# A change to a kernel

A Trainium2 kernel in raw Bass. Each change is traced through the code before it is run; then its result is given, and at the end why.

## The inputs

From the reference program:

~~~python
D_MODEL = 1024
BATCH = 1
SEQ = 512
DEPTH = 2
N_MIXERS = 2
N_HYENA = (DEPTH + 1) // 2
N_RWKV = DEPTH // 2
RMS_EPS = 1e-6
HY_ORDER = 2
HY_N_PROJ = HY_ORDER + 1
HY_SHORT_CONV = 3
HY_EMB = 33
HY_BANDS = (HY_EMB - 1) // 2
HY_FILTER_WIDTH = 64
HY_DECAY_TARGET = 1e-2
HY_FAST_DECAY_PCT = 0.3
HY_SLOW_DECAY_PCT = 1.5
RW_HEAD = 64
RW_HEADS = D_MODEL // RW_HEAD
RW_DECAY_LORA = 64
RW_ICLR_LORA = 64
RW_VRES_LORA = 32
RW_GATE_LORA = 128
RW_GN_EPS = RW_HEAD * 1e-5
RW_N_LERP = 6
D_FF = ((8 * D_MODEL // 3 + 255) // 256) * 256
FFN_CONV = 3
_first_inputs = first_inputs
_narrow_inputs = first_inputs
DEPTH_2 = 1
MLA_HEADS = 4
QK_NOPE_DIM = 64
QK_ROPE_DIM = 32
V_HEAD_DIM = 64
Q_RANK = D_MODEL // 4
KV_RANK = D_MODEL // 8
ROPE_BASE = 10000.0
Q_BLOCK = 128
SG_GROUPS = 4
SG_WIDTH = D_MODEL // 4
SG_CHUNK = 128
CONV_WIDTH = D_MODEL // 4
CONV_K = 3
POOL_WINDOWS = (2, 4, 8, 16)
POOL_WIDTH = D_MODEL // 4
POOL_GROUP = POOL_WIDTH // 4
N_BRANCH = 4
EPS = 1e-6
N_MOD = 6
def setup_inputs(seed=0):
    out = dict(first_inputs(seed))
    for name, value in second_inputs(seed + 1).items():
        if name != "x":
            out[name + "_2"] = value
    for name, value in third_inputs(seed + 2).items():
        if name != "x":
            out[name + "_3"] = value
    return out
def setup_inputs(seed=0):
    import zlib
    import numpy as np
    out = dict(_drawn_inputs(seed))
    spreads = {}
    factors = {'gate_b_2': 3.44,
     'b_dw_3': 5.614,
     'g_conv_ln_3': 3.853,
     'b_conv_ln_3': 3.636,
     'g_out_attn_3': 3.644,
     'g_out_conv_3': 3.742,
     'g_norm2_3': 2.696}
    for name, (base, spread) in spreads.items():
        noise = np.random.default_rng([zlib.crc32(name.encode()), seed]).standard_normal(out[name].shape)
        drawn = base * np.exp(spread * noise) if base else spread * noise
        out[name] = jnp.asarray(drawn.astype(out[name].dtype))
    for name, factor in factors.items():
        out[name] = (out[name] * factor).astype(out[name].dtype)
    return out
~~~

## The kernel

This version passes the check below. Parts that the changes do not touch are left out, as marked.

~~~python
from contextlib import ExitStack, nullcontext
import numpy as np
import concourse.bass as bass
from concourse import mybir
F32 = mybir.dt.float32
F32R = mybir.dt.float32r
I32 = mybir.dt.int32
ACT = mybir.ActivationFunctionType
ALU = mybir.AluOpType
AX = mybir.AxisListType
P = 128
S = 512
D = 1024
DT = D // P
# ... lines 15 to 17 left out
RING = 4
AHEAD = 3
SLAB = 1024
# ... lines 21 to 29 left out
HY_EMB, HY_W = 33, 64
# ... lines 31 to 61 left out
STREAM = [
# ... lines 63 to 66 left out
    ("up1", 2 * F1T, 1, 2 * F1T), ("down1", 8, 3, 24),
    ("in2", 16, 1, 16), ("gate2a", 16, 1, 16), ("br2_2", 8, 0, 2), ("br2_3", 8, 0, 2), ("gate2b", 16, 1, 16),
    ("br2_0", 8, 0, 2), ("br2_1", 8, 0, 2), ("out2", 8, 1, 8),
    ("ff1a_2", F2T // 2, 1, F2T // 2), ("ff2a_2", 8, 2, 16), ("ff1b_2", F2T // 2, 1, F2T // 2), ("ff2b_2", 8, 2, 16),
    ("in3a", 7, 1, 7), ("in3b", 14, 1, 14), ("v3", 4, 0, 4), ("out3", 8, 1, 8),
# ... lines 72 to 78 stand in the diff
        self.name, self.tiles, self.per_tile, self.slabs = name, tiles, per_tile, slabs
        self.slab0, self.tile0, self.shared0 = slab0, tile0, shared0
        self.split0 = self.run_end = None
STAGE = {}
NSLAB = _tile = _shared = 0
for _name, _n, _s, _all in STREAM:
    STAGE[_name] = Stage(_name, _n, _s, _all, NSLAB, _tile, _shared)
# ... lines 86 to 89 left out
for _run in SPLIT:
    for _name in _run:
        STAGE[_name].split0, STAGE[_name].run_end = _split, STAGE[_run[-1]].slab0 + STAGE[_run[-1]].slabs
        _split += STAGE[_name].slabs
# ... lines 94 to 117 left out
class Tile:
    def __init__(self, st, j, it, body):
        self.st, self.j, self.it, self.body = st, j, it, body
        self.idx = j if it is None else it * body + j
        self.bank = (st.tile0 + j) % BANKS
    def ready(self):
        v = self.st.slab0 + (self.j + 1) * self.st.per_tile
# ... lines 125 to 128 left out
def loop_tiles(eng, st, steps=None, body=8):
    full = st.tiles // body if st.per_tile and st.tiles >= 2 * body else 0
    peel = st.tiles - full * body if full else 0
    for j in range(peel):
        yield Tile(st, j, None, body)
    if full:
        if steps:
            steps.restart()
        with eng.Fori(0, full) as it:
            for j in range(peel, peel + body):
                yield Tile(st, j, it, body)
            if steps:
                steps.restart()
    else:
        for j in range(st.tiles):
            yield Tile(st, j, None, body)
def build(nc, d, out):
    ctx = ExitStack()
    with ctx:
# ... lines 148 to 154 left out
        with nc.sbuf_tensor("w_high", [P, RING, SLAB], F32R) as w_high:
            pass
        scratch = sb("scratch", [P, RING, SLAB])
        def in_arena(*tensors):
            with ExitStack() as place:
                return [place.enter_context(nc.sbuf_tensor(n, [P, tiles, S], F32R)) for n, tiles in tensors]
# ... lines 161 to 167 left out
        _, H3_high, _, H3_low = in_arena(("gap4", 21), ("in3_high", DT), ("gap7", 24), ("in3_low", DT))
        _, mask2, _, sel3, _, mask3 = in_arena(("gap9", 30), ("mask2", 1), ("gap10", 4), ("sel3", 3), ("gap11", 10), ("mask3", 1))
        EYE, CAUSAL, CHUNKED = slice(0, P), slice(P, 2 * P), slice(2 * P, 2 * P + 64)
# ... lines 171 to 173 left out
        arena = sb("arena", [P, NT, S])
        with nc.sbuf_tensor("w_low", [P, RING, SLAB], F32R) as w_low:
            pass
        ring = sb("ring", [P, RING, SLAB])
        X = sb("X", [P, DT, S])
        with nc.sbuf_tensor("h_low", [P, DT, S], F32R) as h_low:
            pass
        H = sb("H", [P, DT, S])
# ... lines 182 to 184 left out
        gp = ctx.enter_context(nc.psum_tensor("gp", [P, BANKS, S], F32))
# ... lines 186 to 188 left out
        def const(name, lo=0, hi=None):
            w = dict(CONSTS)[name]
            return cst[:, COFF[name] + lo:COFF[name] + (w if hi is None else hi)]
        ident, ones, bones = const("ident"), const("ones"), const("bones")
        landed = [sem(f"landed{i}") for i in range(RING)]
        slab_done = sem("slab_done")
# ... lines 195 to 206 left out
        def slab_wait(pe, slab, it=None, per_it=0):
            v = 16 * (slab // RING + 1)
            pe.wait_ge(landed[slab % RING], v if it is None else it * (16 * per_it // RING) + v)
        def bank_wait(pe, t):
            if t.it is not None or t.st.tile0 + t.j >= BANKS:
                pe.wait_ge(drained[t.bank], t.bank_uses())
        def stream_pe(pe, name, rhs, ksizes=None, width=P, before=None, body=8):
            st = STAGE[name]
            kt = ksizes or [DT] * st.per_tile
            for t in loop_tiles(pe, st, None, body):
                if before:
                    before(t)
                bank_wait(pe, t)
                k = 0
                for s, n in enumerate(kt):
                    slab = st.slab0 + t.j * st.per_tile + s
                    slab_wait(pe, slab, t.it, t.body * st.per_tile)
                    for i in range(n):
                        last = nc.tensor.matmul(gp[0:width, t.bank, :], ring[:, slab % RING, i * P:i * P + width],
                                                rhs(k, t), start=(k == 0), stop=(k == sum(kt) - 1))
                        k += 1
                    last.then_inc(slab_done, 1)
        high_ready, low_ready = sem("high_ready"), sem("low_ready")
        def split_act(act, slab, st, it=None, per_it=0):
            v = 16 * (slab // RING + 1)
            act.wait_ge(landed[slab % RING], v if it is None else it * (16 * per_it // RING) + v)
            nc.scalar.activation(w_high[:, slab % RING, :], ring[:, slab % RING, :], ACT.Copy).then_inc(high_ready, 1)
        def split_first_act(act, name, lo=0, hi=AHEAD):
            st = STAGE[name]
            for s in range(lo, hi):
                split_act(act, st.slab0 + s, st)
        def split_ahead_act(act, t):
            st, per = t.st, t.st.per_tile
            for s in range(per):
                slab = st.slab0 + t.j * per + s
                if t.it is None and slab + AHEAD >= st.run_end:
                    continue
                split_act(act, slab + AHEAD, st, t.it, t.body * per)
# ... lines 245 to 247 left out
        def split_pool(pool, g, run, lo=0, hi=None):
            st = STAGE[run[0]]
            n = (sum(STAGE[name].slabs for name in run) if hi is None else hi) - lo
            slab0, split0, body = st.slab0 + lo, st.split0 + lo, 8
            def low(slab, count):
                pool.wait_ge(high_ready, count)
                nc.gpsimd.tensor_tensor(w_low[:, slab % RING, :], ring[:, slab % RING, :], w_high[:, slab % RING, :],
                                        ALU.subtract).then_inc(low_ready, 1)
            if n >= body:
                with pool.Fori(0, n // body) as it:
                    for j in range(body):
                        low(slab0 + j, it * body + (split0 + j + 1))
            for j in range(n // body * body, n):
                low(slab0 + j, split0 + j + 1)
        def split_pe(pe, name, high, low, ksizes=None, before=None, body=8, beside=None, between=None, opening=0):
            st = STAGE[name]
            kt = ksizes or [DT] * st.per_tile
            def low_wait(t, s):
                j = t.j * st.per_tile + s
                pe.wait_ge(low_ready, st.split0 + j + 1 if t.it is None else
                           t.it * (t.body * st.per_tile) + (st.split0 + j + 1))
            def passes(t, s, i, k):
                if between:
                    between(t.j, k)
                slab, w = st.slab0 + t.j * st.per_tile + s, slice(i * P, (i + 1) * P)
                for q, (wt, x) in enumerate(((w_high, high), (w_high, low), (w_low, high))):
                    last = nc.tensor.matmul(gp[:, t.bank, :], wt[:, slab % RING, w], x(k), start=(k == 0 and q == 0),
                                            stop=(k == sum(kt) - 1 and q == 2))
                return last
            def opened(tiles):
                for k in range(DT):
                    before(k)
                    for t in tiles:
                        if k == 0:
                            bank_wait(pe, t)
                            low_wait(t, 0)
                        last = passes(t, 0, k, k)
                        if k == DT - 1:
                            last.then_inc(slab_done, 1)
            if opening:
                opened([Tile(st, j, None, body) for j in range(opening)])
            for t in loop_tiles(pe, st, None, body):
# ... lines 290 to 293 left out
                bank_wait(pe, t)
                k = 0
                for s, n in enumerate(kt):
# ... lines 297 to 302 left out
                    last.then_inc(slab_done, 1)
# ... lines 304 to 306 left out
        def high_act(act, a, high, shift=None, keep=False):
            for k in range(DT):
# ... lines 309 to 311 left out
                if keep:
                    a(nc.scalar.activation(H[:, k, :], H[:, k, :], ACT.Identity, bias=bias))
                if bias is None or keep:
                    nc.scalar.activation(high(k), H[:, k, :], ACT.Copy).then_inc(h_high, 1)
                else:
                    nc.scalar.activation(high(k), H[:, k, :], ACT.Identity, bias=bias).then_inc(h_high, 1)
        def split_h_dve(dve, v, high, low, make, shift=None):
            def lower(k):
                dve.wait_ge(h_high, n_dve.high + k + 1)
                if shift is None:
                    nc.vector.tensor_tensor(low(k), H[:, k, :], high(k).bitcast(F32), ALU.subtract).then_inc(h_ready, 1)
                else:
                    nc.vector.scalar_tensor_tensor(out=low(k), in0=H[:, k, :], scalar=pcol("b_ada3", shift * DT + k),
# ... lines 325 to 334 left out
        def split_norm_dve(dve, v, gain, parts, g0=0):
# ... lines 336 to 338 left out
            split_h_dve(dve, v, tiles_of(parts), tiles_of(parts, DT), lambda k: nc.vector.scalar_tensor_tensor(
                out=H[:, k, :], in0=X[:, k, :], scalar=pcol(gain, g0 + k), in1=root[:], op0=ALU.mult, op1=ALU.mult))
# ... lines 341 to 376 left out
        def inverse_root(act, a, scale, eps, bank=0, into=None):
# ... lines 378 to 397 left out
        def consume_wait(eng, t):
            st = t.st
            if st.per_tile:
                eng.wait_ge(slab_done, t.ready())
            elif t.j < st.tiles - 1:
                eng.wait_ge(shared_done, st.shared0 + t.j + 1)
            else:
                eng.wait_ge(slab_done, st.slab0 + st.slabs)
        def shared_tile_done(t, last):
            if t.j < t.st.tiles - 1:
                last.then_inc(shared_done, 1)
# ... lines 409 to 535 left out
        u_ready, ut_psum, ut_ready = sem("u_ready"), sem("ut_psum"), sem("ut_ready")
# ... lines 537 to 550 left out
        def kdft_wait(eng, n):
            if n % 2:
                eng.wait_ge(slab_done, STAGE["hy_kdft"].slab0 + n // 2 + 1)
            else:
                eng.wait_ge(dft_ready, n // 2 + 1)
        def udft_wait(eng, n):
            if n % 4 == 3:
                eng.wait_ge(slab_done, STAGE["hy_udft"].slab0 + n // 4 + 1)
            else:
                eng.wait_ge(dft_ready, 2 + n // 4 * 3 + n % 4 + 1)
        def hyena_pe(pe):
            split_x = h_parts_before(pe)
            def beside(j):
# ... lines 564 to 566 left out
                if 3 <= j <= 5:
# ... lines 568 to 572 left out
                    rows = HY_EMB if i == 0 else HY_W
# ... lines 574 to 601 left out
            for j in range(2):
                slot = (st.slab0 + j) % RING
                slab_wait(pe, st.slab0 + j)
                for c in range(2):
# ... lines 606 to 616 left out
                    last.then_inc(slab_done if c else dft_ready, 1)
            st = STAGE["hy_udft"]
            for j in range(4):
                slot = (st.slab0 + j // 2) % RING
                slab_wait(pe, st.slab0 + j // 2)
                for c in range(2):
# ... lines 623 to 628 left out
                    for q in range(2):
                        for tk in range(2):
                            lo = (j % 2) * 512 + (2 * q + tk) * P
# ... lines 632 to 634 left out
                    last.then_inc(slab_done if n % 4 == 3 else dft_ready, 1)
            st = STAGE["hy_idft"]
            for s in range(2):
                slab_wait(pe, st.slab0 + s)
            pe.wait_ge(spec_read, K_READ + 8)
            for t in loop_tiles(pe, st):
                bank_wait(pe, t)
                for s, base in enumerate((hYR, hYI)):
# ... lines 643 to 649 left out
                    if t.j == st.tiles - 1:
                        last.then_inc(slab_done, 1)
# ... lines 652 to 726 left out
        def hyena_dve(dve, v):
# ... lines 728 to 777 left out
            for n in range(4):
                j, c = n // 2, n % 2
                ps = (aux, gp)[c]
                for q, base in enumerate((hKR, hKI)):
# ... lines 782 to 784 left out
                    lo = arena[:, base + 2 * (j + 2) + c, :]
# ... lines 786 to 839 left out
        ADA_HEAD, ADA_LOOP = 4, 20
# ... lines 841 to 958 left out
        HEADS = (LO, HI)
# ... lines 960 to 1020 left out
        def quarter_mm(out, lhsT, rhs, rows, cols, start=True):
# ... lines 1022 to 1024 left out
        def rwkv_pe(pe):
# ... lines 1026 to 1035 left out
            for t in loop_tiles(pe, st):
                bank_wait(pe, t)
                slab_wait(pe, st.slab0 + t.j)
# ... lines 1039 to 1042 left out
                last.then_inc(slab_done, 1)
# ... lines 1044 to 1058 left out
            def values(p, bank):
                for j in range(NCH // 2):
                    last = nc.tensor.transpose(bank[:, j * P:(j + 1) * P], arena[:, wV + p, j * P:(j + 1) * P], ident)
                last.then_inc(rw_vtok, 1)
# ... lines 1063 to 1068 left out
            for name in ("rw_a2", "rw_w2"):
                st = STAGE[name]
                slab_wait(pe, st.slab0)
                slot = st.slab0 % RING
                for t in loop_tiles(pe, st):
                    bank_wait(pe, t)
# ... lines 1075 to 1079 left out
                    if t.j == st.tiles - 1:
                        last.then_inc(slab_done, 1)
# ... lines 1082 to 1120 left out
            def inverse(it):
                for d in DIRS:
                    pe.wait_ge(rw_mb, n2(it, d))
                with pe.Fori(0, LOOPED) as lv:
                    for d in DIRS:
# ... lines 1126 to 1129 left out
                        for j, p, h in TILES:
                            out = aux[HEADS[h], 2 * (1 - d) + p, cs(j)]
                            rows = HEADS[side_of(d, p)]
# ... lines 1133 to 1274 left out
            slab_wait(pe, st.slab0)
            pe.wait_ge(rw_gn, DT)
            for t in loop_tiles(pe, st):
                if t.j < 4:
                    scales(4 + t.j)
                bank_wait(pe, t)
# ... lines 1281 to 1284 left out
                if t.j == st.tiles - 1:
                    last.then_inc(slab_done, 1)
# ... lines 1287 to 1374 left out
        def rwkv_pool(pool, g):
            split_pool(pool, g, ("rw_r", "rw_k", "rw_v"))
            pool.wait_ge(slab_done, STAGE["rw_a2"].slab0 + 1)
# ... lines 1378 to 1416 left out
        def rwkv_dve(dve, v):
# ... lines 1418 to 1432 left out
            for m in range(1, len(MIX)):
                if m >= 2:
                    st = STAGE[MIX_STAGE[m - 2]]
                    dve.wait_ge(slab_done, st.slab0 + (m - 1 if m - 2 < 3 else st.slabs))
# ... lines 1437 to 1508 left out
            dve.wait_ge(slab_done, STAGE["rw_w2"].slab0 + 1)
# ... lines 1510 to 1741 left out
        def attention_pe(pe, A, beside=None):
            def score(i):
# ... lines 1744 to 1749 left out
                lo, m = u.mask
                nc.tensor.matmul(gp[:, n % A.banks, lo:u.nk], A.eye, m, start=False, stop=True,
                                 skip_group_check=True).then_inc(at_score, 1)
            def values(i):
                u, n = A.units[i], A.u0 + i
                pe.wait_ge(at_pt, n + 1)
                for b in range(u.nk // P):
                    last = nc.tensor.matmul(u.out, u.v(b), A.pt(n)[:, b * P:(b + 1) * P],
                                            start=(b == 0), stop=(b == u.nk // P - 1))
                last.then_inc(at_pv, 1)
# ... lines 1760 to 1884 left out
        def two_pool(pool, g):
            split_pool(pool, g, ("in2", "gate2a"), 0, AHEAD)
            pool.wait_ge(slab_done, STAGE["in2"].slab0)
# ... lines 1888 to 1891 left out
            split_pool(pool, g, ("gate2b",))
            ffn2_pool(pool, g, 2)
        def two_pe(pe):
# ... lines 1895 to 1914 left out
            def branch(b):
                pe.wait_ge((mla_out, sg_out, conv_out, pool_out)[b], 2)
                st = STAGE[f"br2_{b}"]
                for t in loop_tiles(pe, st):
                    bank_wait(pe, t)
                    for k in range(2):
                        slab = st.slab0 + k
                        if t.j == 0:
                            slab_wait(pe, slab)
                        last = nc.tensor.matmul(gp[:, t.bank, :], ring[:, slab % RING, t.j * P:(t.j + 1) * P],
                                                arena[:, bOUT + 2 * b + k, :], start=(k == 0), stop=(k == 1))
                        if t.j == st.tiles - 1:
                            last.then_inc(slab_done, 1)
                    shared_tile_done(t, last)
# ... lines 1929 to 1937 left out
            for g in range(4):
                rows = slice((g % 2) * 64, (g % 2) * 64 + 64)
                nc.tensor.matmul(aux[rows, g // 2, :].rearrange("p (n t) -> p n t", n=4), ones[0:1, 0:64],
                                 SGB[:, g * P:(g + 1) * P].unsqueeze(1).broadcast_to((1, 4, P)), start=True, stop=False,
                                 skip_group_check=True)
                for n in range(4):
                    last = nc.tensor.matmul(aux[rows, g // 2, n * P:(n + 1) * P],
# ... lines 1945 to 1981 left out
            stream_pe(pe, "out2", lambda k, t: H[:, k, :])
# ... lines 1983 to 2009 left out
        def two_act(act, a):
# ... lines 2011 to 2074 left out
            post_norm_act(act, a, "out2", o_ready, "ff1a_2")
# ... lines 2076 to 2078 left out
            copy_act(act, a, "ff2a_2", arena_tiles(0), done=o_ready)
            ffn2_relu_act(act, a, 2, 1)
            squares_beside_act(act, a, "ff2b_2", arena_tiles(0), arena_tiles(8), lambda k: act.wait_ge(o_sum, k + 1))
            norm_act(act, a, 0, None, None, None, 1.0 / D)
        def trig_dve(v, step):
# ... lines 2084 to 2088 left out
            elif step == 1:
                reduce_angle(v, nc.vector, s, t)
                v(nc.vector.tensor_copy(c, ang))
            elif step == 2:
# ... lines 2093 to 2099 left out
        def two_dve(dve, v):
# ... lines 2101 to 2159 left out
            def gated(b):
                for t in loop_tiles(dve, STAGE[f"br2_{b}"]):
                    g, m = arena[:, bG + (b % 2) * DT + t.j, :], H[:, t.j, :]
# ... lines 2163 to 2196 left out
            for t in loop_tiles(dve, STAGE["ff2b_2"], v):
# ... lines 2198 to 2206 left out
        dCA, dCG, dIQ, dIK, dQ, dK, dV, dAT, dCV = 0, 4, 8, 12, 13, 17, 21, 25, 29
# ... lines 2208 to 2213 left out
        IW_ROWS = arena[:, 44, :]
        TOP8 = arena[:, 45, 64:72]
        CNT = arena[:, 45, 72:73]
        padded = lambda lo: arena[:, lo:lo + 2, :].rearrange("p a b -> p (a b)")[:, 0:CONVK - 1 + S]
# ... lines 2218 to 2227 stand in the diff
        tap = lambda i, k: pcol("w_dw3", i * CONVK + k)
        TAPPED = arena[:, 61, :]
        hsq = lambda i: arena[:, 31 + i % 2, :]
        HST = arena[:, 50, 0:4 * 2 * AH]
        HQ = HST.rearrange("p (b g h) -> p b g h", g=2, h=AH)[:, :, 0, :]
        hst = lambda b, h: HST[:, b * 2 * AH + h:b * 2 * AH + h + 1]
# ... lines 2234 to 2240 stand in the diff
        in3_ready, iw_ready, iw_psum = sem("in3_ready"), sem("iw_ready"), f_dec
        hd_back, hd_root, hd_normed = f_pre, f_arg, f_sin
        ro_psum, ro_ready = f_k, f_kread
        cv_tap, cv_used, cv_pad, cv_own, hd_sq = u_ready, ut_psum, ut_ready, y_terms, yspec
        ix_psum, ix_relu, ix_used, sel_ready = sem("ix_psum"), sem("ix_relu"), sem("ix_used"), sem("sel_ready")
        dsa_out, an_ready, cl_ready, cn_ready = (sem(x) for x in "dsa_out an_ready cl_ready cn_ready".split())
        half = lambda h: slice((h % 2) * 64, (h % 2) * 64 + 64)
# ... lines 2248 to 2250 left out
        q_cols = lambda qb: slice(qb * P, (qb + 1) * P)
        score_banks = lambda i: slice(2 * (i % 2), 2 * (i % 2) + 2)
# ... lines 2253 to 2266 left out
        IW_AT = ((3, 0), (4, 0))
        IN3A_TURN = {(4, 6): 0, (5, 3): 1, (6, 0): 2, (6, 5): 3}
        IN3B_TURN = {(0, 3): 4, (11, 0): 5, (11, 1): 6, (11, 2): 7, (13, 0): 8, (13, 3): 9, (13, 6): 10}
        IN3B_INDEX = {(1, 3): (0, 1, 2), (1, 5): (3,), (1, 6): (4,), (1, 7): (5,), (2, 0): (6,), (2, 1): (7,),
# ... lines 2271 to 2279 stand in the diff
        cv_quad, cv_prod = f_comb, hy_ready
# ... lines 2281 to 2287 stand in the diff
            pool.dma_start(ROTS, d["rots"]).then_inc(rot_in, 16)
            split_pool(pool, g, run, AHEAD, 11)
            g(nc.gpsimd.memset(POOL_PAD[:, 0:CONVK - 1], 0.0))
            def product(i, pad):
# ... lines 2292 to 2294 left out
            for s in range(11, 21):
                split_pool(pool, g, run, s, s + 1)
                if s == 11:
                    product(0, POOL_PAD)
                    g(nc.gpsimd.tensor_scalar(y, POOL_PAD[:, CONVK - 1:], tap(0, CONVK - 1), pcol("b_dw3", 0),
                                              ALU.mult, ALU.add))
                else:
                    k = s - 12
# ... lines 2303 to 2320 stand in the diff
                    g.go(nc.gpsimd.tensor_tensor(arena[:, at_, :].rearrange("p (n c) -> p n c", c=GROUP),
                                                 EYE32.unsqueeze(1).broadcast_to((P, 16, GROUP)),
                                                 w.unsqueeze(2).broadcast_to((P, 16, GROUP)), ALU.mult))
                g.tell(cv_quad)
            for m in range(len(TAPS)):
# ... lines 2326 to 2328 left out
                nc.gpsimd.tensor_tensor(y, y, TAP(m), ALU.add).then_inc(cv_used, 1)
# ... lines 2330 to 2347 left out
        def three_pe(pe):
            norm_pe(pe, DT, Hk)
            constants_pe(3)
            def index_weights():
                for k in range(DT):
                    g, w = k % 4, POFF["iw3"] + k * AH
                    last = nc.tensor.matmul(aux[g * GROUP:(g + 1) * GROUP, 1, :], par[:, w:w + GROUP], H[:, k, :],
# ... lines 2355 to 2365 left out
            def turn(n):
                if n == 0:
                    pe.wait_ge(iw_ready, 2)
                pe.wait_ge(in3_ready, in3_at(ROTATED[n]))
                if n == 5:
                    pe.wait_ge(ix_relu, 2 * AH)
                if n >= 3:
                    pe.wait_ge(ro_ready, n - 2)
                nc.tensor.matmul(ro_bank(n), const("perm_dsa"), arena[:, ROTATED[n], :], start=True,
                                 stop=True).then_inc(ro_psum, 1)
            def index(heads):
                for n in heads:
                    qb, h = n // AH + 1, n % AH
                    if n == 0:
                        pe.wait_ge(ro_ready, 5)
                    if n == 2 * AH:
                        pe.wait_ge(ro_ready, len(ROTATED))
                    if n >= 3:
                        pe.wait_ge(ix_relu, n - 2)
                    nc.tensor.matmul(ix_bank(n)[:, 0:(qb + 1) * P], arena[half(h), dIQ + h // 2, qb * P:(qb + 1) * P],
                                     arena[half(h), dIK, 0:(qb + 1) * P], start=True, stop=True).then_inc(ix_psum, 1)
# ... lines 2387 to 2396 left out
            def root_back(i):
                if i == 0:
                    pe.wait_ge(hd_root, 2)
                else:
                    pe.wait_ge(hd_normed, i)
                for b in range(4):
                    for h in (2 * i, 2 * i + 1):
                        last = nc.tensor.matmul(aux[half(h), 0, b * P:(b + 1) * P], hst(b, AH + h).broadcast_to((P, HD)),
                                                ident, start=True, stop=True)
                last.then_inc(hd_back, 1)
            def beside_in3a(j, k):
# ... lines 2408 to 2411 left out
                if (j, k) in IN3A_TURN:
                    turn(IN3A_TURN[j, k])
            def beside_in3b(j, k):
                if (j, k) in IN3B_TURN:
                    turn(IN3B_TURN[j, k])
                if (j, k) in IN3B_INDEX:
                    index(IN3B_INDEX[j, k])
                if (j, k) in IN3B_STAT:
                    head_sums_of(IN3B_STAT[j, k])
# ... lines 2421 to 2444 stand in the diff
                pe.wait_ge(cv_folded, USED + n + 1)
                nc.tensor.matmul(aux[:, 3, :], ones, src, start=True, stop=True).then_inc(cv_sum, 1)
            def quad_products(steps):
                for step in steps:
# ... lines 2449 to 2454 left out
                    for g in range(4):
                        last = nc.tensor.matmul(aux[g * GROUP:(g + 1) * GROUP, 3, :], quad(i, m, g),
                                                SHIFTED[i][:, g, SHIFTS * m:SHIFTS * m + S], start=(m == 0),
# ... lines 2458 to 2476 left out
        def pairs_pe(pe, beside):
            def score(i):
                qb, hp, nk = qb_of(i), hp_of(i), nk_of(i)
                lo, chosen = (64, mask3[:, 0, CHUNKED]) if qb == 0 else (0, sel3[:, qb - 1, 0:nk])
# ... lines 2481 to 2487 left out
                for h in range(2):
                    last = nc.tensor.matmul(gp[:, 2 * (i % 2) + h, lo:nk], mask3[:, 0, EYE], chosen, start=False, stop=True,
                                            skip_group_check=True)
                last.then_inc(at_score, 1)
            def turn(i, h):
                qb, nk = qb_of(i), nk_of(i)
                at0 = h * nk if qb < 2 else 0
                pe.wait_ge(at_norm, PAIR0 + 2 * i + h + 1)
                if i:
                    pe.wait_ge(at_pt, PAIR0 + 2 * i + (0 if qb < 2 else h))
                for b in range(qb + 1):
                    last = nc.tensor.transpose(aux[:, 2, at0 + b * P:at0 + (b + 1) * P],
                                               arena[:, chances(i) + h, b * P:(b + 1) * P], ident)
                last.then_inc(at_tr, 1)
            def values(i):
                qb, hp = qb_of(i), hp_of(i)
                pe.wait_ge(at_pt, PAIR0 + 2 * i + 2)
                if qb >= 2 and hp == 0:
                    pe.wait_ge(dsa_root, USED + qb - 1)
                for b in range(qb + 1):
                    for h in range(2):
                        last = nc.tensor.matmul(head_out(i, h), arena[:, dV + b, (2 * hp + h) * HD:(2 * hp + h + 1) * HD],
                                                arena[:, turned(i) + h, b * P:(b + 1) * P], start=(b == 0), stop=(b == qb),
                                                skip_group_check=True)
                last.then_inc(at_pv, 1)
# ... lines 2513 to 2515 left out
            for i in range(PAIRS):
                if i + 2 < PAIRS:
                    score(i + 2)
                turn(i, 0)
                if qb_of(i) < 2:
                    turn(i, 1)
                if i:
                    values(i - 1)
                if qb_of(i) >= 2:
                    turn(i, 1)
                beside(i)
            values(PAIRS - 1)
# ... lines 2528 to 2533 left out
        def out3_pe(pe, channel_sum):
            st = STAGE["out3"]
            tiles = list(loop_tiles(pe, st))
            def products(t, ks):
                for i in ks:
                    last = nc.tensor.matmul(gp[:, t.bank, :], ring[:, (st.slab0 + t.j) % RING, i * P:(i + 1) * P],
                                            arena[:, dAT + i, :], start=(i == 0), stop=(i == DT - 1))
                return last
            def attention_half(t):
                bank_wait(pe, t)
                slab_wait(pe, st.slab0 + t.j)
# ... lines 2545 to 2547 left out
            for t in tiles[0:RING - 1]:
                attention_half(t)
            channel_sum(2, CV_SQ(3))
            attention_half(tiles[RING - 1])
            pe.wait_ge(cn_ready, 4)
            for t in tiles[0:RING]:
                products(t, range(4, DT)).then_inc(slab_done, 1)
            for t in tiles[RING:]:
                bank_wait(pe, t)
                slab_wait(pe, st.slab0 + t.j)
                products(t, range(DT)).then_inc(slab_done, 1)
        def three_act(act, a):
            assert n_act.x == 7 * DT
            pre_norm_act(act, a)
            high_act(act, a, tiles_of(H3_high), 0, True)
            def relus(heads):
                for n in heads:
                    w = (n // AH + 2) * P
                    act.wait_ge(ix_psum, n + 1)
                    if n >= 2:
                        act.wait_ge(ix_used, n - 1)
                    nc.scalar.activation(REL(n)[:, 0:w], ix_bank(n)[:, 0:w], ACT.Relu).then_inc(ix_relu, 1)
# ... lines 2570 to 2582 left out
            for t in loop_tiles(act, STAGE["in3a"]):
# ... lines 2584 to 2593 left out
            for t in loop_tiles(act, STAGE["in3b"]):
                relus(relus_of(IN3B_INDEX, t.j))
# ... lines 2596 to 2602 left out
            def taps(lo, hi):
                for m in range(lo, hi):
                    if m == 0:
                        act.wait_ge(cv_pad, 1)
                    if m >= 4:
# ... lines 2608 to 2620 stand in the diff
                act.wait_ge(at_pv, PAIR0 + 4 * qb + 4)
                nc.scalar.activation(arena[:, dAT:dAT + 4, q_cols(qb)], aux[:, qb % 2, :].rearrange("p (h t) -> p h t", h=4),
                                     ACT.Copy).then_inc(dsa_out, 1)
            def root_of(dst, src):
                a(nc.scalar.activation(dst, src, ACT.Ln, scale=1.0 / 512, bias=const("eps")))
# ... lines 2626 to 2634 left out
            def beside(i):
                if i == 0:
                    taps(20, len(TAPS))
# ... lines 2638 to 2715 left out
        def modulated_norm_dve(dve, v, gain, high, low, shift=None):
# ... lines 2717 to 2719 left out
            split_h_dve(dve, v, high, low, lambda k: nc.vector.scalar_tensor_tensor(
                out=H[:, k, :], in0=X[:, k, :], scalar=pcol(gain, k), in1=root[:], op0=ALU.mult, op1=ALU.mult), shift)
# ... lines 2722 to 2731 left out
        def three_dve(dve, v):
# ... lines 2733 to 2737 left out
            modulated_norm_dve(dve, v, "g_norm13", tiles_of(H3_high), tiles_of(H3_low))
# ... lines 2739 to 2745 left out
            def convolve(steps):
                i, acc = 1, aux[:, 0, :]
                for step in steps:
# ... lines 2749 to 2751 left out
                    elif step == 1:
# ... lines 2753 to 2773 left out
            def rounds(qb, lo, hi):
                sc, wk = SCORE[:, 0:(qb + 1) * P], WORK[:, 0:(qb + 1) * P]
                for k in range(lo, hi):
# ... lines 2777 to 2779 left out
            def select(qb, steps=range(9)):
                sc, wk, sel = SCORE[:, 0:(qb + 1) * P], WORK[:, 0:(qb + 1) * P], SELM(qb)
                thr = TOP8[:, 7:8]
                for step in steps:
                    if step == 0:
                        v(nc.vector.tensor_scalar(sel, sc, thr, None, ALU.is_gt))
                    elif step == 1:
                        v(nc.vector.tensor_reduce(CNT, sel, AX.X, ALU.add))
                    elif step == 2:
                        v(nc.vector.tensor_scalar(CNT, CNT, -1.0, float(TOPK), ALU.mult, ALU.add))
                    elif step == 3:
                        v(nc.vector.tensor_scalar(sc, sc, thr, None, ALU.is_equal))
                    elif step == 4:
                        v(nc.vector.tensor_tensor_scan(wk, sc, sc, 0.0, ALU.add, ALU.max))
                    elif step == 5:
                        v(nc.vector.tensor_scalar(wk, wk, CNT, None, ALU.is_le))
                    elif step == 6:
                        v(nc.vector.tensor_tensor(wk, wk, sc, ALU.mult))
                    elif step == 7:
# ... lines 2799 to 2831 left out
            def head_squares(qb):
                dve.wait_ge(dsa_out, qb + 1)
                o = arena[:, dAT:dAT + 4, q_cols(qb)]
                nc.vector.tensor_tensor(AT_SQ(qb).rearrange("p (h t) -> p h t", h=4), o, o, ALU.mult).then_inc(dsa_sq, 1)
            def head_norms(qb):
                dve.wait_ge(dsa_root, USED + qb + 1)
                for k in range(4):
                    o = arena[:, dAT + k, q_cols(qb)]
                    nc.vector.scalar_tensor_tensor(out=o, in0=o, scalar=pcol("g_out_attn3", k), in1=ROOT_AT[:, q_cols(qb)],
                                                   op0=ALU.mult, op1=ALU.mult).then_inc(an_ready, 1)
            def beside(i):
                if i < 5:
                    rounds(3, 5 + 2 * i, 7 + 2 * i)
                elif i < 8:
# ... lines 2846 to 2874 left out
        def load_slabs(sp, lo, hi, beside=None, every=1):
            w = d["weights"]
            def straight(g):
                sp.wait_ge(slab_done, g - RING + 1)
                sp.dma_start(ring[:, g % RING, :], w[g]).then_inc(landed[g % RING], 16)
                if beside and (g - lo) % every == 0:
                    beside(sp, (g - lo) // every)
            first = lo
            full = (hi - first) // RING
            groups = w[first:first + full * RING].rearrange("(n s) p c -> n s p c", s=RING)
            with sp.Fori(0, full) as it:
                for j in range(RING):
                    slot = (first + j) % RING
                    sp.wait_ge(slab_done, it * RING + (first + j - RING + 1))
                    sp.dma_start(ring[:, slot, :], groups[it, j]).then_inc(landed[slot], 16)
# ... lines 2890 to 2893 left out
        def load_ada(sp):
            w = d["weights"]
            for i in range(ADA_HEAD):
                sp.wait_ge(slab_done, ADA0 + i - RING + 1)
                sp.dma_start(ring[:, (ADA0 + i) % RING, :], w[ADA0 + i]).then_inc(landed[(ADA0 + i) % RING], 16)
# ... lines 2899 to 2901 left out
            lo = ADA0 + ADA_HEAD
            load_slabs(sp, lo, lo + sparse, lambda sp, i, it, per: ada_load(sp, ADA_HEAD + i, it, per), 2)
            lo += sparse
            load_slabs(sp, lo, lo + dense - RING, lambda sp, i, it, per: ada_load(sp, half + i, it, per))
            lo += dense - RING
            for i in range(half + dense - RING, MODS):
                sp.wait_ge(slab_done, lo - RING + 1)
                sp.dma_start(ring[:, lo % RING, :], w[lo]).then_inc(landed[lo % RING], 16)
                ada_load(sp, i)
                lo += 1
            load_slabs(sp, lo, STAGE["out3"].slab0)
# ... lines 2913 to 2923 left out
        def _(sp):
            w = d["weights"]
            sp.dma_start(par[:], d["par"]).then_inc(par_in, 16)
            for k in range(DT // 2):
                sp.dma_start(X[:, 2 * k:2 * k + 2, :], d["x"][:, 2 * k:2 * k + 2, :]).then_inc(x_in[k], 16)
                if k == 0:
                    sp.dma_start(ring[:, 0, :], w[0]).then_inc(landed[0], 16)
            sp.dma_start(cst[:], d["cst"]).then_inc(cst_in, 16)
            for s in range(1, RING):
                sp.dma_start(ring[:, s, :], w[s]).then_inc(landed[s], 16)
# ... lines 2934 to 2943 left out
            for i in range(2):
                for g in range(4):
                    for s in range(SHIFTS):
                        sp.dma_start(SHIFTED[i][s * GROUP:(s + 1) * GROUP, g, :],
                                     QPAD[i][g * GROUP:(g + 1) * GROUP, s:s + REACH]).then_inc(cv_in[i], 16)
# ... lines 2949 to 2991 left out
def dft_tables():
# ... lines 2993 to 2999 left out
    turn = w[None, :half.size]
# ... lines 3001 to 3147 left out
        np.triu(np.ones((P, P), np.float32))], axis=1))
# ... lines 3149 to 3185 left out
~~~

## The check

Each version is built for the chip and then run in the instruction-level simulator with its race detector on. The run must end, and the outputs must be finite and agree with the reference within bounds. A version can fail by a data race, a semaphore race, a deadlock, NaN or inf, wrong values, a read of memory that it has not written, or a refusal by the build. The simulator fills memory that was never written with NaN and refuses most reads of bytes that still belong to an earlier tile.

## Change 1, to the kernel above

~~~diff
--- before.py
+++ after.py
@@ -72,7 +72,7 @@
     ("ff1a_3", F2T // 2, 1, F2T // 2), ("ff2a_3", 8, 2, 16), ("ff1b_3", F2T // 2, 1, F2T // 2), ("ff2b_3", 8, 2, 16),
 ]
 SPLIT = [("hy_in",), ("hy_out", "up0", "down0"), ("rw_r", "rw_k", "rw_v"), ("rw_o", "up1", "down1", "in2", "gate2a"), ("gate2b",),
-         ("ff1a_2", "ff2a_2", "ff1b_2", "ff2b_2", "in3a", "in3b"),
+         ("ff1a_2", "ff2a_2", "ff1b_2", "ff2b_2", "in3a", "in3b", "v3"),
          ("ff1a_3", "ff2a_3", "ff1b_3", "ff2b_3")]
 class Stage:
     def __init__(self, name, tiles, per_tile, slabs, slab0, tile0, shared0):
@@ -2218,10 +2218,10 @@
         PAD, POOL_PAD = padded(51), padded(62)
         QUADS, SHIFTS, GROUP = 8, 4, 32
         REACH = S + SHIFTS * (QUADS - 1)
-        QPAD = [arena[:, lo:lo + 2, :].rearrange("p a b -> p (a b)")[:, 0:REACH + SHIFTS - 1] for lo in (59, 51)]
-        SHIFTED = [arena[:, lo:lo + 5, :].rearrange("p a b -> p (a b)")[:, 0:4 * REACH].rearrange("p (g u) -> p g u", g=4)
-                   for lo in (53, 0)]
-        QUAD_AT = ((5, 6), (7, 58))
+        QPAD = [arena[:, lo:lo + 2, :].rearrange("p a b -> p (a b)")[:, 0:REACH + SHIFTS - 1] for lo in (64, 51)]
+        SHIFTED = [t[:, 0:5, :].rearrange("p a b -> p (a b)")[:, 0:4 * REACH].rearrange("p (g u) -> p g u", g=4)
+                   for t in (H, arena)]
+        QUAD_AT = ((5, 6), (7, 49))
         EYE32 = arena[:, 50, P:P + GROUP]
         quad = lambda i, m, g: arena[:, QUAD_AT[i][m // 4], (m % 4 * 4 + g) * GROUP:(m % 4 * 4 + g + 1) * GROUP]
         QUAD_PAIRS = {-1: (0, 1), 0: (2, 3, 4), 1: (5, 6, 7), 3: (8, 9, 10), 4: (11, 12, 13), 5: (14, 15)}
@@ -2234,7 +2234,7 @@
         IN3 = [dCA + 1, dCG + 1, dIK, dIQ, dIQ + 1, dIQ + 2, dIQ + 3, dCA, dCG, *range(dQ, dV),
                dCA + 3, dCA + 2, dCG + 3, dCG + 2]
         in3_at = lambda tile: IN3.index(tile) + 1
-        TAP = lambda m: arena[:, dAT + m % 4, :]
+        TAP = lambda m: arena[:, 44, :] if m % 4 == 3 else H[:, 5 + m % 4, :]
         OWN_TAPS = 9
         MOD = lambda j, k: pcol("b_ada3", j * DT + k)
         rot_in = sem("rot_in")
@@ -2271,9 +2271,9 @@
                       (6, 0): (8, 9), (7, 0): (10,), (7, 1): (11,), (7, 2): (12,), (7, 3): (13,), (7, 4): (14,),
                       (7, 6): (15,)}
         IN3B_STAT = {(3 + i, 5): i for i in range(8)}
-        V3_TURN = {(0, 1): 11, (0, 6): 12}
-        V3_BACK = {(0, 3): 0, (1, 0): 1, (1, 3): 2, (1, 6): 3}
-        V3_INDEX = {(2, 0): (16, 17, 18), (2, 2): (19,), (2, 3): (20,), (2, 4): (21,), (2, 5): (22,), (2, 6): (23,)}
+        V3_TURN = {1: 11, 7: 12}
+        V3_BACK = {4: 0, 9: 1, 13: 2, 17: 3}
+        V3_INDEX = {19: (16, 17, 18), 21: (19,), 23: (20,), 25: (21,), 27: (22,), 29: (23,)}
         def relus_of(table, j):
             return [n for (tile, _), heads in table.items() if tile == j for n in heads]
         TAPS = range(OWN_TAPS, CONVK - 1)
@@ -2281,7 +2281,7 @@
         cv_in, cv_freed = x_in[0:2], lora_ready
         CV_IN0, CV_FREED0 = 16, 3
         def three_pool(pool, g):
-            run = ("in3a", "in3b")
+            run = ("in3a", "in3b", "v3")
             split_pool(pool, g, run, 0, AHEAD)
             pool.wait_ge(x_ready, 7 * DT)
             pool.dma_start(ROTC, d["rotc"]).then_inc(rot_in, 16)
@@ -2303,18 +2303,21 @@
                     g(nc.gpsimd.tensor_scalar(TAPPED, POOL_PAD[:, k:k + S], tap(0, k), None, ALU.mult))
                     g(nc.gpsimd.tensor_tensor(y, y, TAPPED, ALU.add))
             g.tell(cv_pad)
+            split_pool(pool, g, run, 21, 23)
             g.go(nc.gpsimd.tensor_tensor(EYE32, const("eye64", 0, GROUP), const("eye64", GROUP, 2 * GROUP), ALU.add))
             pool.wait_ge(cv_own, 1)
             g.go(nc.gpsimd.memset(QPAD[1][:, CONVK - 1 + S:], 0.0))
             pool.wait_ge(in3_ready, in3_at(dCG + 3))
             g.go(nc.gpsimd.tensor_tensor(QPAD[1][:, CONVK - 1:CONVK - 1 + S], arena[:, dCA + 3, :], arena[:, dCG + 3, :],
                                          ALU.mult))
+            split_pool(pool, g, run, 23, 24)
             pool.wait_ge(in3_ready, in3_at(dCG + 2))
             g.go(nc.gpsimd.memset(QPAD[0][:, 0:CONVK - 1], 0.0))
             g.go(nc.gpsimd.memset(QPAD[0][:, CONVK - 1 + S:], 0.0))
             g.go(nc.gpsimd.tensor_tensor(QPAD[0][:, CONVK - 1:CONVK - 1 + S], arena[:, dCA + 2, :], arena[:, dCG + 2, :],
                                          ALU.mult))
             g.tell(cv_pad)
+            split_pool(pool, g, run, 24, 25)
             for i in range(2):
                 for q, at_ in enumerate(QUAD_AT[i]):
                     w = par[:, bass.ds(POFF["w_quad3"] + 32 * i + 16 * q, 16)]
@@ -2421,24 +2424,28 @@
             split_pe(pe, "in3a", tiles_of(H3_high), tiles_of(H3_low), before=h_parts_before(pe), between=beside_in3a, opening=AHEAD)
             split_pe(pe, "in3b", tiles_of(H3_high), tiles_of(H3_low), between=beside_in3b)
             st = STAGE["v3"]
-            for t in loop_tiles(pe, st):
-                bank_wait(pe, t)
-                for k in range(DT):
-                    slab = st.slab0 + k // 2
-                    if t.j == 0 and k % 2 == 0:
-                        slab_wait(pe, slab)
-                    if (t.j, k) in V3_TURN:
-                        turn(V3_TURN[t.j, k])
-                    if (t.j, k) in V3_BACK:
-                        root_back(V3_BACK[t.j, k])
-                    if (t.j, k) in V3_INDEX:
-                        index(V3_INDEX[t.j, k])
-                    last = nc.tensor.matmul(gp[:, t.bank, :], H[:, k, t.j * P:(t.j + 1) * P],
-                                            ring[:, slab % RING, (k % 2) * S:(k % 2 + 1) * S],
-                                            start=(k == 0), stop=(k == DT - 1))
-                    if t.j == st.tiles - 1 and k % 2:
-                        last.then_inc(slab_done, 1)
-                shared_tile_done(t, last)
+            tiles = list(loop_tiles(pe, st))
+            for n in range(DT * st.tiles):
+                k, t = n // st.tiles, tiles[n % st.tiles]
+                slab, w = st.slab0 + k // 2, slice((k % 2) * S, (k % 2 + 1) * S)
+                if k == 0:
+                    bank_wait(pe, t)
+                if t.j == 0 and k % 2 == 0:
+                    pe.wait_ge(low_ready, st.split0 + k // 2 + 1)
+                if n in V3_TURN:
+                    turn(V3_TURN[n])
+                if n in V3_BACK:
+                    root_back(V3_BACK[n])
+                if n in V3_INDEX:
+                    index(V3_INDEX[n])
+                rows = slice(t.j * P, (t.j + 1) * P)
+                for q, (x, wt) in enumerate(((H3_high, w_high), (H3_low, w_high), (H3_high, w_low))):
+                    last = nc.tensor.matmul(gp[:, t.bank, :], x[:, k, rows], wt[:, slab % RING, w],
+                                            start=(k == 0 and q == 0), stop=(k == DT - 1 and q == 2))
+                if k % 2 and t.j == st.tiles - 1:
+                    last.then_inc(slab_done, 1)
+                elif k == DT - 1:
+                    shared_tile_done(t, last)
             for b in range(BANKS):
                 pe.wait_ge(drained[b], (STAGE["out3"].tile0 - b + BANKS - 1) // BANKS)
             def channel_sum(n, src):
@@ -2608,13 +2615,15 @@
                         act.wait_ge(cv_used, m - 3)
                     k = TAPS[m]
                     nc.scalar.activation(TAP(m), POOL_PAD[:, k:k + S], ACT.Copy, scale=tap(0, k)).then_inc(cv_tap, 1)
-            taps(0, 4)
+            split_act(act, STAGE["v3"].slab0 + STAGE["v3"].slabs - 1, STAGE["v3"])
+            taps(0, 12)
+            relus([n for heads in V3_INDEX.values() for n in heads])
+            taps(12, 16)
             for t in loop_tiles(act, STAGE["v3"]):
-                relus(relus_of(V3_INDEX, t.j))
                 consume_wait(act, t)
                 a.go(nc.scalar.activation(arena[:, dV + t.j, :], gp[:, t.bank, :], ACT.Copy))
                 a.tell(drained[t.bank])
-                taps(4 + 4 * t.j, 8 + 4 * t.j)
+            taps(16, 20)
             def kept(qb):
                 if qb == 0:
                     act.wait_ge(cv_used, len(TAPS))
~~~

### Trace

1. The hunks, in order.
 - `SPLIT`: "v3" joins the run that ends with in3b, which moves `split0` and `run_end`.
 - Layout: `QPAD[0]` goes from 59-60 to arena 64-65, `SHIFTED[0]` from 53-57 to `H[:, 0:5]`, and the last quad tile from 58 to 49.
 - `TAP`: from arena 25-28 to H 5, 6, 7 and arena 44.
 - `V3_*` tables: keys become one step number 0..31.
 - Pool: run of 25 slabs, with new splits 21-22, 23 and 24 (`high_ready`, `low_ready`, `w_low`).
 - PE: v3 goes k-outer, with three products per step.
 - Act: one `split_act`, and taps and relus reordered around the v3 copies.

2. Split counts. in3a has 7 slabs, in3b 14, v3 4, so v3 holds run slabs 21..24. in3b has 14 tiles, below 2 * 8, so it is unrolled. `split_ahead_act` converts slab 7 + j + 3: j = 0 gives 10, j = 7 gives 17, j = 13 gives 23. The old run end dropped 21, 22 and 23; the new one keeps them. The added `split_act` handles `slab0 + slabs - 1`, which is 24. Pool covers 0..2, 3..10, 11..20 one by one, then 21-22, 23, 24. Each slab is covered once, in order. `_split` grows by 4 before the ff_3 run, and all users take it from `STAGE`. The counts close.

3. Are slot reuses safe? `w_low` is placed and released before `ring`, so the two share bytes, as `w_high` does with `scratch`. Slab 24 uses the slot of slab 20. The loader waits `slab_done >= g - RING + 1`, so slab 20 is finished. Act waits `landed`, Pool waits `high_ready`, and PE waits `low_ready`. Pool subtracts in place on each element after Act's read. PE needs no wait on the raw slab, since the chain includes it.

4. The PE loop. n = 0: k 0, tile 0, `bank_wait`, then low_ready split0 + 1. n = 3: k 0, tile 3. n = 8: k 2, low split0 + 2. n = 16: k 4, split0 + 3. n = 24: k 6, split0 + 4. n = 31: k 7, tile 3. Groups start at (k 0, q 0) and stop at (k 7, q 2). Four groups are open at once, but four tiles in a row take four banks modulo `BANKS`, provided `BANKS` is at least 4; `score_banks` reaching index 3 of `gp` supports that. Each bank then has one `start`, so no group clears another's written-bits.

5. Completion counts. `slab_done` rises at n = 7, 15, 23, 31, which is four for four slabs. At k = 7, tiles 0..2 raise `shared_done` through the `elif`; tile 3 raises `slab_done`, matching `consume_wait`. No increment is lost.

6. Does Act's copy into dV overwrite a live operand? `in_arena` puts H3_high at arena 21-28 and H3_low at 53-60; dV is 21-24, which is H3_high k 0..3. Tile 0 is copied after n = 28 completes. From there PE reads of H3_high and H3_low only k = 7, arena 28 and 60. The Trainium skill's TensorE page states that matmuls start and complete in program order, so the k 0..3 reads are finished. Tile-outer order would have broken this; k-outer closes it.

7. Other writers into H3_high and H3_low during v3. Old TAP (25-28), SHIFTED[0] (53-57), quad tile 58 and QPAD[0] (59-60) would all hit live operands. All four have moved. The remaining visible writers are QPAD[1] at 51-52, TAPPED 61 and POOL_PAD 62-63, all outside.

8. Is H free for taps and SHIFTED[0]? Its last readers before the taps are the low subtraction, the high copy and `index_weights`. The first two feed `h_ready` and `h_high` before PE's in3a. `index_weights` is PE work; its call is left out, but `turn(0)`, inside in3a tile 4, already waits `iw_ready` 2. Act writes taps after the last in3b `slab_done`. v3 no longer reads H. The DMA for SHIFTED[0] follows QPAD[0], which waits `in3_ready` 21; the SP wait itself is left out. Within H, SHIFTED[0] needs 4 * 540 = 2160 elements of 5 * 512 = 2560, so it stays below H tile 5.

9. Arena 44 is `IW_ROWS`. `IW_AT` uses (3, 0) and (4, 0), both in in3a, while tap 3 comes after in3b. The reader's lines are left out, but `turn(0)` waits `iw_ready` 2. For 49 and 64-65 the occupants and NT are not printed. mask3 sits at 30 + 1 + 4 + 3 + 10 = 48, so 49 is clear of it. These stay open without evidence of harm.

10. Relus and taps: is there a cycle? `taps(0, 12)` needs cv_used up to 8. Pool reaches its tap loop only after splitting slab 24, whose `split_act` stands before `taps(0, 12)`. `relus` then needs index(16..18) at n = 19, which needs slab 23; Pool split that earlier. Index(23) at n = 29 needs slab 24, also split. Index 19 waits `ix_relu` 17, and the act list supplies relus in order 16..23. `taps(12, 16)` needs cv_used 12, which only Pool and Act feed. PE never waits for a drain inside v3 beyond its first bank waits, which concern in3b tiles. No cycle in these.

11. Does `cv_own` close a loop? Pool splits slab 23 after `pool.wait_ge(cv_own, 1)`, and PE needs it at n = 16. PE's root_back 3 stands at n = 17 and index 16 at n = 19. If the Vector engine raised `cv_own` only after those, it would hang. For index 16: formerly relu 16 also came after taps up to 11, hence after cv_used 8, hence after `cv_own`; so the passing order proves `cv_own` does not need relu 16. For root_back 3 no such proof is printed: `convolve` and `root_back` both use aux bank 0, so likely the convolution ends before root_back 0 or starts after the last one is read. The deciding Vector lines are left out. The split of 21-22 before that wait lets PE reach turns 11, 12 and root_back 0, 1, 2. This is the real residual risk.

12. New operands. H3_high, H3_low, w_high and w_low are all F32R, as in `split_pe`. Stationary is 128 columns, moving 512, output one bank. Tap outputs are fp32 writes by Act into SBUF. The weight slice (k % 2) * 512 is the same as before. The values change little: the product of the two low parts is left out.

13. Weighing. No printed line gives a fault. The riskiest new access is Act writing dV over H3_high, closed by the k-outer order with `shared_tile_done` only at k = 7. The main doubt is a hang through `cv_own`, followed by an unseen occupant of 49, 64-65, or H during the pairs. The forecast is a pass.

Verdict before the run: it passes the check (chance of passing: 70 in 100).

### Result

The version passed the check. It also gave the right result on a Trainium2 chip.

## Why change 1 passed

A near version failed with a data race:

~~~text
RaceCondition: Single-core race (core 0)
WRITE(arena) without proper synchronization with prior op READ(in3_low) which is PE instruction #15798, but this WRITE is only synchronized with PE instructions through #15796. The current op is SDMA packets on HWDGE queue of SP (qSPDynamicHW) engines 0,1,2,3,4,5,6,7,8,9,10,11,12,13,14,15 (#420 on engine 0).
Prior Instruction I-13785 :  PE Matmult out=[dt.float32@gp_set:[[2048, 128], [1, 512]]] in=[dt.float32r@w_high_set+1024:[[4096, 128], [1, 512]], dt.float32r@in3_low_set:[[4096, 128], [1, 128]]] start_tensor_calc=False stop_tensor_calc=False tile_size=(128, 128) tile_position=(0, 0) 
[cut]
~~~

From that version to this one:

~~~diff
--- before.py
+++ after.py
@@ -2219,8 +2219,8 @@
         QUADS, SHIFTS, GROUP = 8, 4, 32
         REACH = S + SHIFTS * (QUADS - 1)
-        QPAD = [arena[:, lo:lo + 2, :].rearrange("p a b -> p (a b)")[:, 0:REACH + SHIFTS - 1] for lo in (59, 51)]
-        SHIFTED = [arena[:, lo:lo + 5, :].rearrange("p a b -> p (a b)")[:, 0:4 * REACH].rearrange("p (g u) -> p g u", g=4)
-                   for lo in (53, 0)]
-        QUAD_AT = ((5, 6), (7, 58))
+        QPAD = [arena[:, lo:lo + 2, :].rearrange("p a b -> p (a b)")[:, 0:REACH + SHIFTS - 1] for lo in (64, 51)]
+        SHIFTED = [t[:, 0:5, :].rearrange("p a b -> p (a b)")[:, 0:4 * REACH].rearrange("p (g u) -> p g u", g=4)
+                   for t in (H, arena)]
+        QUAD_AT = ((5, 6), (7, 49))
         EYE32 = arena[:, 50, P:P + GROUP]
         quad = lambda i, m, g: arena[:, QUAD_AT[i][m // 4], (m % 4 * 4 + g) * GROUP:(m % 4 * 4 + g + 1) * GROUP]
@@ -2235,5 +2235,5 @@
                dCA + 3, dCA + 2, dCG + 3, dCG + 2]
         in3_at = lambda tile: IN3.index(tile) + 1
-        TAP = lambda m: arena[:, dAT + m % 4, :]
+        TAP = lambda m: arena[:, 44, :] if m % 4 == 3 else H[:, 5 + m % 4, :]
         OWN_TAPS = 9
         MOD = lambda j, k: pcol("b_ada3", j * DT + k)
~~~

The layout is where this could most easily break. By the `in_arena` gaps, `in3_high` is arena 21-28 and `in3_low` is arena 53-60. Before the change v3 read `H` and `ring`, so after in3b both blocks were dead, and `TAP`, `SHIFTED[0]`, `QPAD[0]` and quad tile 58 could reuse them. Now v3 reads `H3_high` and `H3_low` up to its last step.

The near version kept `SHIFTED[0]` at arena 53-57. Its race is an SP-queue DMA WRITE(arena) against a PE read of `in3_low` at offset 0, which is k 0, tile 53. The operand widths (512 moving, 128 stationary) fit v3's product with `(H3_low, w_high)`. The message does not print the write's address, but this race, a DMA write against a PE read in SBUF, needs shared bytes, and of the SP DMAs printed only those into `SHIFTED[0]` reach tile 53. That DMA was ordered only through PE #15796, and the read is #15798.

The passing version writes `for t in (H, arena)`: `SHIFTED[0]` goes into `H[:, 0:5]`, which v3 no longer reads. `QPAD[0]` moves to 64-65, the quad tile to 49, and `TAP` from 25-28, inside `in3_high`, to `H` 5-7 and arena 44. The dV copies still land on 21-24. The k-outer loop keeps them right, since tile 0 is announced at n = 28, when only k = 7 is still to be read. The deciding rule comes from the code's layout and is confirmed by the message.

The trace in hindsight. The forecast was right. Steps 6, 7 and 8 decided it: k-outer order for dV, and the four moved buffers. Step 7 has one false sentence: "The remaining visible writers are QPAD[1] at 51-52, TAPPED 61 and POOL_PAD 62-63"; `SHIFTED[1]` at arena 0-4, quad tiles 5-7 and 49, `EYE32` at 50 and `QPAD[0]` at 64-65 are also written, though outside both live blocks, and the dV copies at 21-24, inside `in3_high`, are the case of step 6. The recounts of 21 in3 tiles, 2160 of 2560 elements, mask3 at 48 and slabs 21..24 hold.

Step 3 noted that `w_high` shares bytes with `scratch` but never asked who uses `scratch` during v3; those lines are left out. Steps 9 and 11 rested on left-out lines, and step 11's claim about the convolution and aux bank 0 is an inference. The pass settles the `cv_own` hang and the occupants of 49 and 64-65.

To carry over. When a stage is switched to read operands that used to be dead by then, list every buffer placed over those tiles, DMA destinations included, and check that each one has moved or waits for the stage's last read of the bytes it overwrites.
